# A change to a kernel

A Trainium2 kernel in raw Bass. Each change is traced through the code before it is run; then its result is given, and at the end why.

## The inputs

From the reference program:

~~~python
D_MODEL = 2048
BATCH = 1
SEQ = 256
DEPTH = 1
DEC_BATCH = 8
DEC_SEQ = 8
PAST_LEN = 2048
PAGE_SIZE = 128
HEAD_DIM = 128
N_HEADS = D_MODEL // HEAD_DIM
N_KV_HEADS = 4
GROUP = N_HEADS // N_KV_HEADS
KV_W = N_KV_HEADS * HEAD_DIM
CMP_LEN = 32
CMP_STRIDE = 16
CMP_SUB = CMP_LEN // CMP_STRIDE
CMP_HID = HEAD_DIM
SLC_LEN = 64
SLC_TOP = 16
N_LOCAL_BLOCKS = 2
WINDOW = 512
WIN_BLK = 128
SLC_Q_CHUNK = 64
CONV_DIM = D_MODEL
CONV_W = 3
D_FF = 4 * D_MODEL
N_KV_KINDS = 4
RMS_EPS = 1e-6
NEG = -1e30
SCALE = HEAD_DIM ** -0.5
W_IN_SPLITS = (N_HEADS * HEAD_DIM,) + (KV_W,) * 6 + (3 * N_HEADS,) + (CONV_DIM,) * 3 + (D_MODEL,) * 2
W_IN_COLS = sum(W_IN_SPLITS)
kernel_name = "nsa_shortconv_gated_hybrid_step"
~~~

The reference program's inputs, by name, type and shape:

~~~text
x_prompt: float32 [1, 256, 2048]
x_sample: float32 [8, 8, 2048]
c_prompt: float32 [1, 2048]
c_sample: float32 [8, 2048]
cache_nsa_kv: float32 [1, 160, 128, 4, 4, 128]
page_table: int32 [8, 16]
state_win_kv: float32 [1, 8, 512, 2, 4, 128]
state_conv: float32 [1, 8, 2, 2048]
w_ada: float32 [1, 2048, 12288]
b_ada: float32 [1, 12288]
norm1_g: float32 [1, 2048]
norm2_g: float32 [1, 2048]
w_in: float32 [1, 2048, 15408]
w_cmp_k1: float32 [1, 4096, 128]
w_cmp_k2: float32 [1, 128, 128]
pe_cmp_k: float32 [1, 32, 128]
w_cmp_v1: float32 [1, 4096, 128]
w_cmp_v2: float32 [1, 128, 128]
pe_cmp_v: float32 [1, 32, 128]
conv_w: float32 [1, 3, 2048]
conv_b: float32 [1, 2048]
w_attn_proj: float32 [1, 2048, 2048]
w_conv_proj: float32 [1, 2048, 2048]
w_out: float32 [1, 2048, 2048]
w_mlp1: float32 [1, 2048, 8192]
w_mlp2: float32 [1, 8192, 2048]
normf_g: float32 [2048]
~~~

## The kernel

This version passes the check below. Parts that the changes do not touch are left out, as marked.

~~~python
import concourse.bass as bass
from concourse import mybir
from contextlib import ExitStack
F32 = mybir.dt.float32
F32R = mybir.dt.float32r
I32 = mybir.dt.int32
ALU = mybir.AluOpType
ACT = mybir.ActivationFunctionType
AX = mybir.AxisListType
ds = bass.ds
P = 128
D = 2048
KT = D // P
NPR = 256
NB, NSTEP = 8, 8
# ... lines 16 to 18 left out
NH, NKV, GRP, HD = 16, 4, 4, 128
KVW = NKV * HD
PAST = 2048
PAGE = 128
NPAGE = PAST // PAGE
WIN = 512
CLEN, CSTR = 32, 16
NC_S = PAST // CSTR - 1
# ... lines 27 to 38 left out
T_WA, T_WO, T_MLP, T_END = 136, 152, 168, 296
EA_MC, EA_Q, EA_KV, EA_MA, EA_MLP = 0, 16, 32, 56, 72
ED_CONV, ED_WC, ED_WA, ED_WO, ED_MLP = 0, 48, 64, 80, 96
# ... lines 42 to 46 left out
NU = 8 * NKV
CREDIT = 8
TURNS = 4
class Steps:
    def __init__(self, eng, sem, first=0):
        self.eng, self.sem, self.base, self.k, self.regs = eng, sem, first, 0, []
# ... lines 53 to 58 left out
        for reg, per, k in self.regs:
# ... lines 60 to 67 left out
        reg, per, before = self.regs.pop()
        assert self.k == per, f"{self.sem}: {self.k} steps in an iteration, {per} stated"
        self.k = before + per * times
def build_step(nc, A):
    ctx = ExitStack()
    with ctx:
        def at(name, shape, offset, dt=F32):
            return nc.alloc_sbuf_tensor_at("sb_" + name, shape, dt, offset=offset)
        def sem(name):
            return ctx.enter_context(nc.semaphore(name))
        def dram(name, shape):
            return nc.dram_tensor("scratch_" + name, shape, F32, kind="Internal").ap()
        TOK = KT * NT * 4
        A_SMALL = 16512
        A_HI = A_SMALL + 11776
        A_LO = A_HI + TOK
        A_Q = A_LO + TOK
        A_KV = A_Q + TOK
        A_GA = A_KV + 24 * NT * 4
        A_MX = A_GA + TOK
        A_RING = A_MX + TOK + 256
        A_END = 229344
        used = [A_SMALL]
        def small(name, shape, dt=F32):
# ... lines 92 to 103 left out
        page_ids = small("page_ids", [1, NB * NPAGE], I32)
# ... lines 105 to 121 left out
        act_hi = at("act_hi", [P, KT, NT], A_HI, F32R)
        act_lo = at("act_lo", [P, KT, NT], A_LO, F32R)
# ... lines 124 to 172 left out
        gelu = at("gelu", [P, NKV * NC_S], A_T)
        kc_out = at("kc_out", [P, NKV, NC_S], A_T + 2048)
        vc_out = at("vc_out", [NC_S, NKV, P], A_T + 4096)
        assert A_KT + 4 * 8 * KEYS + 16384 <= A_HI + 98304 + 128 and A_T + 6144 <= A_MX
        A_T2 = A_RING + 65536
        w2 = at("w2", [P, 2, P], A_T2)
        rows_of = at("rows_of", [P, NB, 2, CSTR], A_T2 + 1024, I32)
        spread = at("spread", [NPAGE, P], A_T)
        page_f = at("page_f", [NPAGE, NB], A_T + 512)
# ... lines 182 to 186 left out
        A_P = A_RING + 32768
        A_X = A_GA
        w1p = [at(f"w1p{k}", [P, CSTR, P], A_X + 8192 * k) for k in range(2)]
        w2p = at("w2p", [P, 2, P], A_T2)
        gelu_p = at("gelu_p", [P, 2, NKV, NC_P], A_ROW)
        kv_ring = [at(f"kv_rows{k}", [P, 3, NKV, P], A_X + o) for k, o in enumerate((16384, 22528))]
        v_rows = [at(f"v_rows{k}", [P, 3, NKV, P], A_X + o) for k, o in enumerate((28672, 34816))]
        kind_rows = [kv_ring[0], kv_ring[1], kv_ring[0], v_rows[0], kv_ring[1], v_rows[1]]
        S_p = [at("S_p0", [P, 2, 2, P], A_X + 4096), at("S_p1", [P, 2, 2, NPR], A_X)]
        PT = at("PT_p", [P, 2, 4, P], A_X + 6144)
        PTc = at("PTc_p", [NC_P, 2, P], A_X + 10240)
        o_row = at("o_row", [P, 2, P], A_X + 11264)
        kc_p = at("kc_p", [P, NKV, NC_P], A_X + 12288)
        vc_p = at("vc_p", [NC_P, NKV, P], A_X + 12544)
        S_c = at("S_c", [P, 2, 8, NC_P], A_X + 14592)
        mxp, nmp, den, rr = (at(name, [P, 2, 8, 3], A_X + 15552 + 192 * k) for k, name in enumerate(("mxp", "nmp", "den_p", "rr_p")))
        ga_st = at("ga_st", [P, 4, NT], A_X + 16384)
        mask_p = at("mask_p", [P, NPR], A_T2 + 1024)
        mask_c = at("mask_c", [P, 2, NC_P], A_RBC + 2112)
# ... lines 206 to 227 stand in the diff
        grp = at("grp", [P, P], A_ROW + 160)
        z_s = at("z_s", [P, NSB], A_M + 7904)
        sc1 = at("sc1", [P, NSB], A_ROW + 672)
        sc2 = at("sc2", [P, NSB], A_M + 8224)
        selb = at("selb", [P, NSB], A_M + 8384)
        top8 = at("top8", [P, 8], A_M + 8544)
        st2 = [at("st0", [P, 20], A_M + 9152), at("st1", [P, 20], A_M + 9248)]
        og = at("og", [P, 4], A_M + 9344)
        os_row = at("os_row", [P, P], A_M + 8640)
        rowi = at("rowi", [P, 4], A_ROW + 832, I32)
        rowf = at("rowf", [P, 4], A_ROW + 864)
        coli = at("coli", [P, WIN + NSTEP], A_X + 22528, I32)
        colf = at("colf", [P, WIN + NSTEP], A_X + 24608)
        grpf = at("grpf", [P, P], A_X + 26688)
        assert A_M + 9728 <= A_END, (A_M + 9728, A_END)
# ... lines 243 to 245 left out
        cs_rows = at("cs_rows", [2 * NSEQ, KT, P], A_KV)
        rl = at("rl", [P, 4, NT], A_KV + 10240)
        rl2 = at("rl2", [P, 4, NT], A_KV + 10240 + 5120)
# ... lines 249 to 256 left out
        cache = A["cache_nsa_kv"][0].rearrange("g p k h d -> g p k (h d)")
        win = A["state_win_kv"][0].rearrange("b (c p) k h d -> b p c k (h d)", p=P)
        kc_d = dram("kc", [NB, P, NKV, NC_S])
        vc_d = dram("vc", [NB, NC_S, NKV, P])
# ... lines 261 to 309 left out
        s_chunk = sem("chunk_multiplied")
        s_ev_a = sem("tile_taken_out_act")
        s_ev_d = sem("tile_taken_out_dve")
# ... lines 313 to 343 left out
        s_sc = sem("unit_scores_done")
# ... lines 345 to 352 left out
        s_oev = sem("unit_out_stored")
        s_kd = [sem(f"sample_keys_loaded{i}") for i in range(6)]
        s_vd = [sem(f"sample_values_loaded{i}") for i in range(5)]
        s_ptr = sem("sample_probs_bank_turned")
        s_cexp = sem("sample_compressed_exps_done")
        s_kall = sem("all_new_rows_copied")
        s_cd = [sem("sample_compressed_keys_loaded0"), sem("sample_compressed_keys_loaded1")]
        s_cv = [sem("sample_compressed_values_loaded0"), sem("sample_compressed_values_loaded1")]
        s_ktr = sem("sample_keys_turned")
        s_ktev = [sem("sample_bank_copied_act"), sem("sample_bank_copied_dve")]
        s_hidh = sem("hidden_hi_ready")
        s_ssc = sem("sample_scores_done")
        s_sev = sem("sample_scores_copied")
        s_spv = sem("sample_values_summed")
        s_sel = sem("selection_step")
# ... lines 368 to 373 stand in the diff
        s_so = sem("sample_out_stored")
        s_sm = sem("sample_max_scaled")
        s_sot = sem("sample_out_turned")
        s_hid = sem("hidden_ready")
# ... lines 378 to 384 left out
        s_pass = [sem("passed_dve"), sem("passed_pe"), sem("passed_pool")]
# ... lines 386 to 425 left out
        def _(sp):
# ... lines 427 to 433 left out
            sp.dma_start(page_ids[:, :], A["page_table"].rearrange("(a b) n -> a (b n)", a=1)).then_inc(s_ids, 16)
# ... lines 435 to 479 left out
            def conv_panels(i):
                for half in range(2):
                    for k, col in enumerate((COL_U, COL_C, COL_B)):
# ... lines 483 to 499 left out
            def keys_load(b, c):
                for pg in range(4):
                    page = sp.value_load(page_ids[0:1, ds(b * NPAGE + 4 * c + pg, 1)], min_val=0, max_val=A["cache_nsa_kv"].shape[1] - 1)
                    if pg == 0 and (not isinstance(b, int) or b > 0):
                        sp.wait_ge(s_ktr, b * 20 + 4 * c - 16 + 2 * CREDIT)
                    sp.dma_start(krow[c][:, pg, :],
                                 cache[ds(page, 1), :, 2, :].rearrange("a p n -> p (a n)")).then_inc(s_kd[c], 16)
            def window_load(b, par):
                sp.dma_start(krow[4 + par][:, :, :], win[ds(b, 1), :, :, 0, :].rearrange("a p c n -> p (a c) n")).then_inc(s_kd[4 + par], 16)
            sp.wait_ge(s_w1pd, 4)
            sp.wait_ge(s_rev, 8)
            keys_load(0, 0)
# ... lines 512 to 519 stand in the diff
                for c in range(4):
                    keys_load(b, c)
                if not first:
                    sp.wait_ge(s_ktr, b * 20 - 20 + 2 * CREDIT)
                window_load(b, par)
            keys_and_window(1, 1, True)
            with sp.Fori(1, NB // 2) as i:
                for par in range(2):
                    keys_and_window(i * 2 + par, par)
# ... lines 529 to 537 stand in the diff
            sp.wait_ge(s_rowdma[0], 16 * 6)
            sp.wait_ge(s_rowdma[1], 16 * (3 + 2 + NB))
            sp.wait_ge(s_rowdma[2], 16 * (3 + 2 + NB))
            for part, tiles in enumerate((slice(0, 4), slice(4, KT))):
                sp.dma_start(ga[:, tiles, :], ga_d[:, tiles, :]).then_inc(s_gal[part], 16)
                sp.dma_start(mx[:, tiles, :], mx_d[:, tiles, :]).then_inc(s_mxl[part], 16)
            sp.wait_ge(s_so, NB + CREDIT)
            panel((T_WA, 2), w_attn[:, :, 256:512])
            with sp.Fori(1, 4) as i:
                for j in range(2):
                    panel((i * 4 + T_WA, 2 * j), w_attn[:, :, ds(i * 512 + 256 * j, 256)])
# ... lines 549 to 557 left out
            for tt in range(3):
                n = P if tt < 2 else NSM
                out = A["out_y_prompt"][0, P * tt:P * tt + P, :] if tt < 2 else A["out_y_sample"].rearrange("b s n -> (b s) n")
                for half, done in enumerate(s_fev):
                    sp.wait_ge(done, tt + 1)
# ... lines 563 to 570 left out
        def _(pool):
# ... lines 572 to 600 left out
            for q in range(T_ADA):
# ... lines 602 to 612 left out
                if q >= 8 and q % 2 == 0 and (q - 8) // 2 < NB:
                    b = (q - 8) // 2
                    pool.dma_start(A["out_win_sample"][0, b, 0:WIN - NSTEP].rearrange("t k h d -> t (k h d)"),
                                   A["state_win_kv"][0, b, NSTEP:WIN].rearrange("t k h d -> t (k h d)")).then_inc(s_win, 16)
# ... lines 617 to 641 left out
            def kind_store(k):
                pool.wait_ge(s_rev, 4 * k + 4)
                src, done = kind_rows[k], s_rowdma[(0, 1, 0, 2, 1, 2)[k]]
                if k < 4:
                    for tt in range(2):
                        pool.dma_start(A["out_kv_prompt"][0, 0, P * tt:P * tt + P, k], src[:, tt, :, :]).then_inc(done, 16)
                    pool.dma_start(A["out_kv_sample"][0].rearrange("b s k h d -> (b s) k h d")[:, k], src[0:NSM, 2, :, :]).then_inc(done, 16)
                else:
                    for tt in range(2):
                        pool.dma_start(A["out_win_prompt"][0, 0, P * tt:P * tt + P, k - 4], src[:, tt, :, :]).then_inc(done, 16)
                    for b in range(NB):
                        pool.dma_start(A["out_win_sample"][0, b, WIN - NSTEP:WIN, k - 4],
                                       src[NSTEP * b:NSTEP * b + NSTEP, 2, :, :]).then_inc(done, 16)
# ... lines 655 to 666 left out
            m.did(pool.iota(coli[:, :], pattern=[[1, WIN + NSTEP]], base=0, channel_multiplier=0))
# ... lines 668 to 684 left out
            def compressed_keys(b, par):
                pool.dma_start(kc_s[par][:, :, :], kc_d[ds(b, 1)].rearrange("a p h c -> p (a h) c")).then_inc(s_cd[par], 16)
            def compressed_values(b, par):
                pool.dma_start(vc_s[:, par], vc_d[ds(b, 1)].rearrange("a p h c -> p (a h) c")).then_inc(s_cv[par], 16)
            compressed_keys(0, 0)
            for t in range(16):
# ... lines 691 to 727 stand in the diff
            pool.dma_start(A["out_conv_prompt"][0, 0].rearrange("j (t p) -> j t p", p=P), cs_rows[0:2]).then_inc(s_win, 16)
            pool.dma_start(A["out_conv_sample"][0].rearrange("b j (t p) -> (b j) t p", p=P), cs_rows[2:18]).then_inc(s_win, 16)
        @block.scalar
        def _(act):
            fence = lambda: act.wait_ge(s_const, 1)
            act.sem_inc(s_sqt, CREDIT)
            act.sem_inc(s_ktev[0], CREDIT)
# ... lines 735 to 737 left out
            act.activation(keyT_hi[:, :, KVW:KEYS], ident[:, 0:8].rearrange("p (a c) -> p a c", a=4), ACT.Copy).then_inc(s_w1_hi, 1)
# ... lines 739 to 775 left out
            def group_hi(g):
                act.wait_ge(s_ht, g + 1)
                act.wait_ge(s_zt, g + 1)
                act.activation(act_hi[:, 4 * g:4 * g + 4, :], h_tmp[g % 2][:, :, :], ACT.Copy).then_inc(s_z, 1)
# ... lines 780 to 798 left out
            def keys_hi(b, k):
# ... lines 800 to 802 left out
                act.activation(keyT_hi[:, k % 4, 0:KVW], bank[k % 4][:, :], ACT.Copy).then_inc(s_kt_hi, 1)
# ... lines 804 to 839 left out
            def modulate_act(shift, n):
                for g in range(4):
# ... lines 842 to 844 left out
                    act.activation(act_hi[:, 4 * g:4 * g + 4, NPR:NT], sq[:, 4 * g:4 * g + 4, NPR:NT], ACT.Copy).then_inc(s_z, 1)
            def hi(i, per, t, ch):
                act.wait_ge(s_raw[(t // 2) % 2], i * (4 * per) + 16 * (t // 4 + 1))
                act.wait_ge(s_chunk, i * (2 * per) + 2 * t + ch - 3 + CREDIT)
                act.activation(w_hi[:, (2 * t + ch) % 4], raw[:, (t // 2) % 2, CH * ch:CH * ch + CH, P * (t % 2):P * (t % 2) + P],
                               ACT.Copy).then_inc(s_hi, 1)
# ... lines 851 to 870 left out
            def tile_done(i, t, per=4):
                act.wait_ge(s_chunk, i * (2 * per) + 2 * t + 2 + CREDIT)
# ... lines 873 to 876 left out
            def ev_conv(i, j):
                if j % 3 == 2:
                    ada_row_out(i * 4 + ADA_FIRST + j // 3)
                if j % 6 >= 4:
                    m = 2 * (j // 6) + j % 2
                    act.wait_ge(s_ev_d, i * 12 + ED_CONV + j + 1 + CREDIT)
# ... lines 883 to 907 left out
            act.wait_ge(s_ev_d, ED_WA + CREDIT)
# ... lines 909 to 972 left out
            def sample_act(a, b, n, par, more):
                bst, nst = st2[1 - par], st2[par]
                def keys_copy(pc, hd):
                    act.wait_ge(s_ktr, n * 20 + 4 * pc + hd + 1 + 2 * CREDIT)
# ... lines 977 to 983 left out
                def probs_copy(f):
                    act.wait_ge(s_ptr, b * 6 + f + 1)
                    act.wait_ge(s_spv, b * 5 + 2 * CREDIT)
                    act.activation(PTs[:, 4 * f:4 * f + 4, :], prob_bank(1 - par, f, n is None)[:, :].rearrange("p (k q) -> p k q", q=P),
# ... lines 988 to 1000 left out
                if n is not None:
                    act.wait_ge(s_sel, n * 12 + 3)
                    act.activation(C_s[:, 0:NC_S], bank[4][:, 0:NC_S], ACT.Exp, scale=SCALE, bias=nst[:, 3:4],
# ... lines 1004 to 1007 left out
                if n is not None:
                    act.wait_ge(s_selp, n * 3 + 1)
                    act.activation(PTcs[par][:, :], bank[4][0:NC_S, AT_C:AT_C + P], ACT.Copy).then_inc(s_cexp, 1)
                if b is not None:
                    exps(4)
                for k in range(3):
                    if b is not None:
                        probs_copy(2 * k)
                    if n is not None:
# ... lines 1017 to 1027 stand in the diff
            def ev_merged(i, j):
                kt = ds(i * 4 + j, 1)
                act.wait_ge(s_m, i * 4 + j + 1)
                act.wait_ge(s_h, 8)
                fence()
                act.activation(mx_hi[:, kt, :], mx[:, kt, :], ACT.Copy).then_inc(s_z, 1)
            dense_act(T_WA, 16, ev_merged)
            def ev_squares(norm, done):
                def ev(i, j):
                    act.wait_ge(s_xadd, i * 4 + j + 1 + done)
# ... lines 1038 to 1057 left out
            def mlp(f, last):
                def ev_hidden(i, j):
                    n = f * 32 + i * 4
                    act.wait_ge(s_chunk, n * 2 + 2 * (T_MLP + j) + 2 + CREDIT)
# ... lines 1062 to 1079 left out
        def _(pe):
            mm, tr = nc.tensor.matmul, nc.tensor.transpose
            pe.sem_inc(s_chunk, CREDIT)
            pe.sem_inc(s_ktr, 2 * CREDIT)
            pe.sem_inc(s_ssc, CREDIT)
            pe.sem_inc(s_spv, 2 * CREDIT)
            pe.sem_inc(s_sqp, CREDIT)
# ... lines 1087 to 1158 left out
            def ada_prod(loaded, kts, rhs, done, ev):
# ... lines 1160 to 1165 left out
                last.then_inc(done, 1)
# ... lines 1167 to 1238 left out
            def dense_pe(t0, n, x_hi, x_lo, own, prev=None, per=4, outer=None, groups=None, sem_groups=s_h, after=lambda i, j: None,
                         between=lambda i, j: None, written_out=False, banks=4):
                times = n // per
                taken, first = own
                def tiles(i):
                    for j in range(per):
                        t = t0 + j
                        step = i * per if outer is None else outer * 32 + i * 4
                        if not isinstance(i, int) or i * per + j >= banks:
                            pe.wait_ge(taken, first + i * per + j - banks + 1 + CREDIT)
                        elif prev is not None:
                            pe.wait_ge(prev[0], prev[1] + j - 3 + CREDIT)
                        for ch in range(2):
                            pe.wait_ge(s_lo, step * 2 + 2 * t + ch + 1 + CREDIT)
                            if isinstance(i, int) and j == 0 and groups and len(groups) == 2:
                                pe.wait_ge(sem_groups, groups[ch])
                            buf = (2 * t + ch) % 4
                            for k in range(CH):
                                kk = CH * ch + k
                                if isinstance(i, int) and j == 0 and groups and len(groups) == 4 and k % 4 == 0:
                                    pe.wait_ge(sem_groups, groups[kk // 4])
                                out = bank[t % banks][:, 0:NT]
                                mm(out, w_hi[:, buf, k, :], x_hi[:, kk, :], start=(kk == 0), stop=False)
                                mm(out, w_lo[:, buf, k, :], x_hi[:, kk, :], start=False, stop=False)
                                last = mm(out, w_hi[:, buf, k, :], x_lo[:, kk, :], start=False, stop=(kk == KT - 1))
                            last.then_inc(s_chunk, 1)
                            if ch == 0:
                                between(i, j)
                        after(i, j)
                tiles(0)
                if written_out:
                    for i in range(1, times):
                        tiles(i)
                else:
                    with pe.Fori(1, times) as i:
                        tiles(i)
# ... lines 1275 to 1280 left out
            dense_pe(T_WC, 16, z_hi, z_lo, (s_ev_d, ED_WC), (s_ev_d, ED_WC), groups=(8, 16), sem_groups=s_zl, after=ada_tile(16))
# ... lines 1282 to 1324 left out
            def kv_after(i, j):
# ... lines 1326 to 1330 left out
                elif t == 20:
                    pe.wait_ge(s_w2p, 32)
                    pe.wait_ge(s_gelu, 2 * NB + 1)
                    mm(bank[6][:, P:P + NKV * NC_P], w2p[:, 0, :], gelu_p[:, 0].rearrange("p h c -> p (h c)"), start=True, stop=True).then_inc(s_pe, 1)
# ... lines 1335 to 1340 left out
            def scores_p(m):
# ... lines 1342 to 1360 left out
                last.then_inc(s_sc, 1)
# ... lines 1362 to 1386 left out
            def head_turn(m):
                pe.wait_ge(s_orow, m + 1)
                if m:
                    pe.wait_ge(s_oev, m)
# ... lines 1391 to 1406 left out
            pe.wait_ge(s_oev, NU)
            pe.wait_ge(s_sel, 1)
            def sample_pe(a, b, n, par, more):
                def keys_turn(pc, h):
# ... lines 1411 to 1414 left out
                    for k in range(4):
                        last = tr(key_bank(n, par, pc, h)[:, P * k:P * k + P], krow[slot][:, k, P * h:P * h + P], ident[:, :])
                    last.then_inc(s_ktr, 1)
                def scores(pc):
# ... lines 1419 to 1421 left out
                    for h in range(NKV):
# ... lines 1423 to 1425 left out
                def probs_turn(f):
# ... lines 1427 to 1429 left out
                    for k in range(4 if f < 5 else 0):
                        src = S_s[:, 512 * f + P * k:512 * f + P * k + P] if f < 4 else W_s[:, P * k:P * k + P]
                        last = tr(turned[:, P * k:P * k + P], src, ident[:, :])
                    if f == 5:
                        tr(turned[0:NSTEP, 0:P], S_s[:, PAST:PAST + NSTEP], ident[:, :])
                        last = tr(turned[0:NSTEP, P:2 * P], W_s[:, WIN:WIN + NSTEP], ident[:, :])
                    last.then_inc(s_ptr, 1)
                def weigh(br, probs, values, start, stop):
                    for h in range(NKV):
                        last = mm(bank[5][32 * h:32 * h + 32, P * br:P * br + P], probs[:, 32 * h:32 * h + 32], values[:, P * h:P * h + P],
                                  start=start, stop=stop)
                    return last
# ... lines 1442 to 1449 stand in the diff
                    if k == 0:
                        for f in (4, 5):
                            pe.wait_ge(s_ktev[f % 2], prob_banks_before(q, f, drained) + 1 + CREDIT)
# ... lines 1453 to 1460 stand in the diff
                    pe.wait_ge(s_new, n * 2 + 2)
                    pe.wait_ge(s_cd[par], n * 8 + (16, 8)[par])
                    for keys_of, c0, cn in ([kc_s[par][:, h, :] for h in range(NKV)], 0, NC_S), \
                            ([knew[par][:, h, :] for h in range(NKV)], P, NSTEP), \
                            ([knew[par][:, 8 + h, :] for h in range(NKV)], P + NSTEP, NSTEP):
                        for h in range(NKV):
# ... lines 1467 to 1482 left out
                if n is not None:
                    pe.wait_ge(s_cexp, n * 2 + 1)
                    tr(bank[4][0:NC_S, AT_C:AT_C + P], C_s[:, 0:NC_S], ident[:, :]).then_inc(s_selp, 1)
                    scores(0)
                    pe.wait_ge(s_cexp, n * 2 + 2)
                    mm(bank[4][:, AT_Z:AT_Z + NSB], PTcs[par][:, :], selw[0:NC_S, :], start=True, stop=True).then_inc(s_selp, 1)
# ... lines 1489 to 1494 left out
                if b is not None:
# ... lines 1496 to 1498 left out
                    weigh(0, PTcs[1 - par][:, :], vc_s[:, 1 - par].rearrange("p h d -> p (h d)"), True, True)
# ... lines 1500 to 1515 left out
                        scores(1 + c)
                    if b is not None and c < 2:
                        probs_turn(2 * c + 2)
                        probs_turn(2 * c + 3)
# ... lines 1520 to 1526 stand in the diff
                    mm(bank[7][0:n, tt:tt + 1], sqa[:, P * tt:P * tt + n], ones[:, 0:1], start=True, stop=True)
                return mm(bank[7][NSM:P, 2:3], sqa[:, 0:NSM], ones[:, 0:1], start=True, stop=True)
            def token_roots():
                pe.wait_ge(s_nsum, 7)
# ... lines 1531 to 1534 left out
            dense_pe(T_WO, 16, mx_hi, mx_lo, (s_ev_d, ED_WO), (s_ev_d, ED_WO), groups=(16, 24))
            pe.wait_ge(s_sqp, 17 + CREDIT)
            token_sums().then_inc(s_nsum, 1)
            pe.wait_ge(s_ev_d, ED_MLP + CREDIT)
# ... lines 1539 to 1557 left out
            def mlp(f, last):
                dense_pe(T_MLP, 16, act_hi, act_lo, (s_ev_a, f * 16 + EA_MLP), (s_ev_d, f * 16 + ED_MLP), outer=f, groups=(25, 26, 27, 28))
                dense_pe(T_MLP + 16, 16, hid_hi, hid_lo, (s_ev_d, f * 16 + ED_MLP), (s_ev_a, f * 16 + EA_MLP + 16), outer=f, sem_groups=s_hid,
                         groups=(f * 16 + 8 + CREDIT, f * 16 + 16 + CREDIT), after=final_after if last else lambda i, j: None, written_out=last)
# ... lines 1562 to 1568 left out
        def _(dve):
            for c in (s_cmp_st[0], s_cmp_st[1], s_lo, s_ev_a, s_ev_d, s_mxm, s_ktev[1], s_sev, s_so, s_hid):
                dve.sem_inc(c, CREDIT)
# ... lines 1572 to 1678 left out
            def keys_lo(b, k):
                dve.wait_ge(s_kt_hi, b * N_STEP + k + 1)
                V.tensor_tensor(keyT_lo[:, k % 4, 0:KVW], bank[k % 4][:, :], keyT_hi[:, k % 4, 0:KVW].bitcast(F32), ALU.subtract).then_inc(s_kt_ev, 1)
            def compressed_copy(b, kind):
                dve.wait_ge(s_cmp_o, b * 2 + kind + 1)
                dve.wait_ge(s_cmp_st[kind], b * 16 + CREDIT)
                if kind == 0:
                    V.tensor_copy(kc_out[:, :, :], bank[7][:, 0:NKV * NC_S].rearrange("p (h c) -> p h c", h=NKV)).then_inc(s_cmp_ev, 1)
                else:
                    V.tensor_copy(vc_out[:, :, :], bank[7][0:NC_S, :].rearrange("p (h d) -> p h d", h=NKV)).then_inc(s_cmp_ev, 1)
# ... lines 1689 to 1722 left out
            def lo(i, per, t, ch):
                dve.wait_ge(s_hi, i * (2 * per) + 2 * t + ch + 1)
                buf = (2 * t + ch) % 4
                V.tensor_tensor(w_lo[:, buf], raw[:, (t // 2) % 2, CH * ch:CH * ch + CH, P * (t % 2):P * (t % 2) + P],
                                w_hi[:, buf].bitcast(F32), ALU.subtract).then_inc(s_lo, 1)
            def modulate(shift, z0):
# ... lines 1729 to 1734 left out
                def low(g):
# ... lines 1736 to 1740 left out
                    V.tensor_tensor(act_lo[:, k4, NPR:NT], sq[:, k4, NPR:NT], act_hi[:, k4, NPR:NT].bitcast(F32), ALU.subtract).then_inc(s_h, 1)
# ... lines 1742 to 1782 left out
            def tile_done(i, t, per=4):
                dve.wait_ge(s_chunk, i * (2 * per) + 2 * t + 2 + CREDIT)
# ... lines 1785 to 1789 left out
            def ev_conv(i, j):
# ... lines 1791 to 1793 left out
                dve.wait_ge(s_ev_d, i * 12 + ED_CONV + j + CREDIT)
                if kind == 0:
                    tile_done(i, T_CONV + j, 12)
                    V.tensor_copy(u_sb[:, m, :], ps[:, 0:NT]).then_inc(s_ev_d, 1)
                elif kind == 1:
# ... lines 1799 to 1801 left out
                    V.tensor_tensor(up_s[:, m, :, 2:NSTEP + 2], ps[:, NPR:NT].rearrange("p (b s) -> p b s", b=NB),
                                    u_sb[:, m, NPR:NT].rearrange("p (b s) -> p b s", b=NB), ALU.mult).then_inc(s_ev_d, 1)
                    dve.wait_ge(s_ev_d, i * 12 + ED_CONV + j + 1 + CREDIT)
# ... lines 1805 to 1807 left out
                else:
# ... lines 1809 to 1818 left out
                    V.tensor_tensor(z_sb[:, m, :], y_sb[:, m, :], ps[:, 0:NT], ALU.mult).then_inc(s_ev_d, 1)
# ... lines 1820 to 1829 left out
            def ev_wc(i, j):
# ... lines 1831 to 1833 left out
                V.tensor_copy(mx[:, ds(i * 4 + j, 1), :], bank[j][:, 0:NT].unsqueeze(1)).then_inc(s_ev_d, 1)
# ... lines 1835 to 1843 left out
            dve.wait_ge(s_ev_d, ED_WA + CREDIT)
# ... lines 1845 to 1860 left out
            for t in range(24):
# ... lines 1862 to 1864 left out
                if t == 22:
                    dve.wait_ge(s_pe, 1)
                    V.tensor_copy(kc_p[:, :, :], bank[6][:, P:P + NKV * NC_P].rearrange("p (h c) -> p h c", h=NKV)).then_inc(s_cpp, 1)
                elif t == 23:
                    dve.wait_ge(s_pe, 2)
                    V.tensor_copy(vc_p[:, :, :], bank[7][0:NC_P, :].rearrange("p (h d) -> p h d", h=NKV)).then_inc(s_cpp, 1)
# ... lines 1871 to 1874 left out
            def scores_out_p(m):
# ... lines 1876 to 1878 left out
                if u == 0:
                    dve.wait_ge(s_sc, m + 1)
# ... lines 1881 to 1888 left out
                dve.wait_ge(s_sc, m + 1)
# ... lines 1890 to 1915 left out
            def store_p(m):
                h, u, qt = m // 8, m % 8, m % 2
                dve.wait_ge(s_otr, m + 1)
                V.tensor_copy(qo[:, GRP * h + u // 2, P * qt:P * qt + P], bank[3][:, 0:P]).then_inc(s_oev, 1)
# ... lines 1920 to 1950 left out
            def new_rows(n, par):
                V.tensor_scalar(q_s[par][:, :].rearrange("p (h s) -> p h s", h=NH), qo[:, :, ds(n * NSTEP + NPR, NSTEP)], 1.0, None, ALU.mult).then_inc(s_new, 1)
                V.tensor_scalar(knew[par][:, :, :], k_new_all[:, :, ds(n * NSTEP, NSTEP)], 1.0, None, ALU.mult).then_inc(s_new, 1)
            for t in range(16):
                if t == 9:
                    V.tensor_copy(k_new_all[:, :, :], kv[:, 8:24, NPR:NT]).then_inc(s_kall, 1)
                    dve.wait_ge(s_kall, 1)
# ... lines 1958 to 1971 left out
            dve.wait_ge(s_chunk, 2 * T_WA + CREDIT)
            def sample_dve(a, b, n, par, more):
                bst, nst = st2[1 - par], st2[par]
                def keys_out(pc, hd):
                    dve.wait_ge(s_ktr, n * 20 + 4 * pc + hd + 1 + 2 * CREDIT)
                    dve.wait_ge(s_ssc, n * 6 + (pc if pc >= 2 else 0) + CREDIT)
                    V.tensor_copy(kT[:, pc % 2, hd, :], key_bank(n, par, pc, hd)[:, :]).then_inc(s_ktev[1], 1)
                def scores_out(pc):
# ... lines 1980 to 1986 left out
                    else:
                        V.tensor_tensor(W_s[:, 0:WIN], bank[2][:, :], mask_w[:, 0:WIN], ALU.add).then_inc(s_sev, 1)
                def part_max(pc):
                    dve.wait_ge(s_sev, n * 5 + pc + 1 + CREDIT)
                    V.tensor_reduce(nst[:, 12 + pc:13 + pc], S_s[:, 512 * pc:512 * pc + 512 + (NSTEP if pc == 3 else 0)], AX.X, ALU.max).then_inc(s_pm, 1)
                def probs_copy(f):
                    dve.wait_ge(s_ptr, b * 6 + f + 1)
                    if f < 5:
                        dve.wait_ge(s_spv, b * 5 + 2 * CREDIT)
                        V.tensor_copy(PTs[:, 4 * f:4 * f + 4, :], prob_bank(1 - par, f, n is None)[:, :].rearrange("p (k q) -> p k q", q=P)).then_inc(s_ktev[1], 1)
                    else:
                        V.tensor_copy(PTn[:, :, :], prob_bank(1 - par, f, n is None)[0:NSTEP, 0:2 * P].rearrange("p (k q) -> p k q", q=P)).then_inc(s_ktev[1], 1)
                def pick(k, op):
                    dve.wait_ge(s_sel, n * 12 + 5 + k)
                    dve.sem_inc(s_pass[0], 1)
# ... lines 2002 to 2008 left out
                if n is not None:
                    keys_out(0, 3)
                    dve.wait_ge(s_ssc, n * 6 + 1 + CREDIT)
                    V.tensor_reduce(nst[:, 0:1], bank[4][:, 0:NC_S], AX.X, ALU.max).then_inc(s_sel, 1)
# ... lines 2013 to 2018 left out
                if a is not None:
                    dve.wait_ge(s_spv, a * 5 + 5 + 2 * CREDIT)
# ... lines 2021 to 2060 left out
                if n is not None:
                    seq(V.tensor_tensor(S_s[:, PAST:PAST + NSTEP], bank[4][:, P:P + NSTEP], mask_n[:, :], ALU.add))
                    seq(V.tensor_tensor(W_s[:, WIN:WIN + NSTEP], bank[4][:, P + NSTEP:P + 2 * NSTEP], mask_n[:, :], ALU.add))
# ... lines 2064 to 2072 left out
                if n is not None:
                    if more:
# ... lines 2075 to 2081 left out
            def sample_dve_steps():
# ... lines 2083 to 2085 left out
                    step.enter(i, 14)
                    sample_dve(i * 2, i * 2 + 1, i * 2 + 2, 0, True)
                    sample_dve(i * 2 + 1, i * 2 + 2, i * 2 + 3, 1, True)
                    step.leave(NB // 2 - 2)
# ... lines 2090 to 2100 stand in the diff
            for c in range(2):
                lo(0, 4, T_WA + 1, c)
            def ev_wa(i, j):
                kt = ds(i * 4 + j, 1)
# ... lines 2105 to 2107 left out
                tile_done(i, T_WA + j)
                V.tensor_tensor(ga[:, kt, :], ga[:, kt, :], bank[j][:, 0:NT].unsqueeze(1), ALU.mult).then_inc(s_ev_d, 1)
                dve.wait_ge(s_ev_d, i * 4 + ED_WA + j + 1 + CREDIT)
# ... lines 2111 to 2113 left out
            dense_dve(T_WA, 16, ev_wa, written_out=True)
# ... lines 2115 to 2126 left out
            def ev_add(gate, t0, outer=None, norm=None):
                def ev(i, j):
# ... lines 2129 to 2131 left out
                    else:
                        dve.wait_ge(s_chunk, outer * 64 + i * 8 + 2 * (t0 + j) + 2 + CREDIT)
                    seq(V.tensor_tensor(tmp_s[:, :].rearrange("p (b s) -> p b s", b=NB), bank[j][:, NPR:NT].rearrange("p (b s) -> p b s", b=NB),
                                        gate[:, kt, 1:NSEQ].rearrange("p a b -> p (a b)").unsqueeze(2).to_broadcast([P, NB, NSTEP]), ALU.mult))
                    V.scalar_tensor_tensor(out=x1[:, kt, 0:NPR], in0=bank[j][:, 0:NPR].unsqueeze(1), scalar=gate[:, kt, 0:1].rearrange("p a c -> p (a c)"),
                                           in1=x1[:, kt, 0:NPR], op0=ALU.mult, op1=ALU.add).then_inc(s_ev_d, 1)
# ... lines 2138 to 2204 left out
def kernel(**inputs):
# ... lines 2206 to 2210 left out
    arrays, A = {}, {}
    for name in _INS:
        a = _np.ascontiguousarray(inputs[name])
        arrays[f"in_{name}"] = a
        A[name] = nc.dram_tensor(f"in_{name}", a.shape, _mybir.dt.from_np(a.dtype), kind="ExternalInput").ap()
    for name, shape in _OUTS:
        A[f"out_{name}"] = nc.dram_tensor(f"res_{name}", shape, _mybir.dt.float32, kind="ExternalOutput").ap()
# ... lines 2218 to 2220 left out
~~~

## The check

Each version is built for the chip and then run in the instruction-level simulator with its race detector on. The run must end, and the outputs must be finite and agree with the reference within bounds. A version can fail by a data race, a semaphore race, a deadlock, NaN or inf, wrong values, a read of memory that it has not written, or a refusal by the build. The simulator fills memory that was never written with NaN and refuses most reads of bytes that still belong to an earlier tile.

## Change 1, to the kernel above

~~~diff
--- before.py
+++ after.py
@@ -206,22 +206,22 @@
         vis = at("vis", [P, 2], A_RBC + 2240)
         assert A_X + 40960 <= A_RING and A_RBC + 2248 <= A_ROW and A_T2 + 2048 <= A_END
         A_S = A_HI
-        krow = [at(f"krow{i}", [P, 4, KVW], o) for i, o in enumerate((A_KV, A_RING, A_RING + 8192, A_X + 8192, A_KV + 18432, A_X + 28672))]
+        krow = [at(f"krow{i}", [P, 4, KVW], o) for i, o in enumerate((A_KV, A_RING, A_RING + 8192, A_S + 8192, A_KV + 18432, A_X + 28672))]
         kT = at("kT", [P, 2, NKV, 512], A_S + 24576)
-        vrow = [at(f"vrow{i}", [P, 4, KVW], o) for i, o in enumerate((A_S, A_X, A_S + 8192, A_S + 16384, A_KV + 10240))]
+        vrow = [at(f"vrow{i}", [P, 4, KVW], o) for i, o in enumerate((A_S, A_X, A_X + 8192, A_S + 16384, A_KV + 10240))]
         k_new_all = at("k_new_all", [P, 16, NSM], A_X + 24576)
-        S_s = at("S_s", [P, PAST + NSTEP], A_RING + 24576)
-        W_s = at("W_s", [P, WIN + NSTEP], A_RING + 24576 + 8224)
-        C_s = at("C_s", [P, P], A_RING + 24576 + 8224 + 2080)
-        PTs = at("PTs", [P, 20, P], A_RING + 35392)
-        PTn = at("PTn", [NSTEP, 2, P], A_RING + 45632)
-        PTcs = [at("PTcs0", [NC_S, P], A_RING + 46656), at("PTcs1", [NC_S, P], A_KV + 26624)]
-        kc_s = [at("kc_s0", [P, NKV, NC_S], A_KV + 8192), at("kc_s1", [P, NKV, NC_S], A_RING + 47168)]
-        vc_s = at("vc_s", [NC_S, 2, NKV, P], A_RING + 51232)
+        S_s = at("S_s", [P, PAST + NSTEP], A_RING + 23104)
+        W_s = at("W_s", [P, WIN + NSTEP], A_RING + 16384)
+        C_s = at("C_s", [P, P], A_RING + 16384 + 2080)
+        PTs = at("PTs", [P, 20, P], A_RING + 36864)
+        PTn = at("PTn", [NSTEP, 2, P], A_RING + 47104)
+        PTcs = [at("PTcs0", [NC_S, P], A_RING + 48128), at("PTcs1", [NC_S, P], A_KV + 26624)]
+        kc_s = [at("kc_s0", [P, NKV, NC_S], A_KV + 8192), at("kc_s1", [P, NKV, NC_S], A_X + 22528)]
+        vc_s = at("vc_s", [NC_S, 2, NKV, P], A_RING + 53248)
         A_M = A_RING + 55328
         q_s = [at("q_s0", [P, P], A_X + 21504), at("q_s1", [P, P], A_KV + 27136)]
         knew = [at("knew0", [P, 16, NSTEP], A_X + 22016), at("knew1", [P, 16, NSTEP], A_KV + 27648)]
-        vnew = [at("vnew0", [NSTEP, 2, KVW], A_M + 1024), at("vnew1", [NSTEP, 2, KVW], A_RING + 20480)]
+        vnew = [at("vnew0", [NSTEP, 2, KVW], A_M + 2016), at("vnew1", [NSTEP, 2, KVW], A_RING + 19008)]
         mask_w = at("mask_w", [P, WIN + NSTEP], A_RBC)
         mask_n = at("mask_n", [P, NSTEP], A_RBC + 2080)
         selw = at("selw", [P, NSB], A_ROW)
@@ -368,6 +368,7 @@
         s_selp = sem("selection_products")
         s_sexp = sem("sample_exps_done")
         s_new = sem("new_rows_copied")
+        s_vlast = [sem("last_values_loaded"), sem("last_window_values_loaded")]
         s_vn = [sem(f"new_values_loaded{i}") for i in range(2)]
         s_pm = sem("sample_part_max_done")
         s_os = sem("sample_branches_mixed")
@@ -512,8 +513,10 @@
             sp.wait_ge(s_lo, 2 * (T_WA - 2) + CREDIT)
             keys_load(0, 1)
             keys_load(0, 2)
-            sp.wait_ge(s_oev, NU)
+            sp.wait_ge(s_chunk, 2 * T_WA + CREDIT)
             keys_load(0, 3)
+            sp.wait_ge(s_sc, NU)
+            sp.wait_ge(s_kall, 1)
             window_load(0, 0)
             sp.wait_ge(s_sel, 1)
             def keys_and_window(b, par, first=False):
@@ -529,9 +532,9 @@
             sp.wait_ge(s_ktr, 20 * (NB - 1) + 12 + 2 * CREDIT)
             sp.dma_start(raw[:, 0, :, :], w_attn[:, :, 0:256]).then_inc(s_raw[0], 16)
             sp.wait_ge(s_ktr, 20 * NB + 2 * CREDIT)
-            sp.wait_ge(s_spv, 5 * (NB - 1) + 2 + 2 * CREDIT)
-            sp.wait_ge(s_vd[3], 64 * NB)
-            sp.wait_ge(s_vd[4], 16 * NB)
+            sp.wait_ge(s_spv, 5 * (NB - 1) + 3 + 2 * CREDIT)
+            sp.wait_ge(s_vlast[0], 64)
+            sp.wait_ge(s_vlast[1], 16)
             for done in s_gast:
                 sp.wait_ge(done, 64)
             sp.wait_ge(s_oev, NU)
@@ -691,37 +694,57 @@
                 gate_store(t)
             pool.wait_ge(s_lo, 2 * T_WA + CREDIT)
             pool.wait_ge(s_ids, 16)
-            pool.wait_ge(s_oev, NU)
             pool.wait_ge(s_chunk, 2 * T_WA + CREDIT)
             pool.wait_ge(s_kall, 1)
             def compressed(b, par):
                 compressed_keys(b, par)
                 compressed_values(b, par)
+            def value_pages(b, c, place, done):
+                for pg in range(4):
+                    page = pool.value_load(page_ids[0:1, ds(b * NPAGE + 4 * c + pg, 1)], min_val=0, max_val=A["cache_nsa_kv"].shape[1] - 1)
+                    pool.dma_start(place[:, pg, :], cache[ds(page, 1), :, 3, :].rearrange("a p n -> p (a n)")).then_inc(done, 16)
+            def new_values(b, par):
+                pool.dma_start(vnew[par][:, 0, :], A["out_kv_sample"][0, ds(b, 1), :, 3].rearrange("a s h d -> (a s) (h d)")).then_inc(s_vn[par], 16)
+                pool.dma_start(vnew[par][:, 1, :], A["out_win_sample"][0, ds(b, 1), WIN - NSTEP:WIN, 1].rearrange("a s h d -> (a s) (h d)")).then_inc(s_vn[par], 16)
+            def window_values(b, place, done):
+                pool.dma_start(place[:, :, :], win[ds(b, 1), :, :, 1, :].rearrange("a p c n -> p (a c) n")).then_inc(done, 16)
             def values(b, par, more):
                 for c in range(4):
-                    for pg in range(4):
-                        page = pool.value_load(page_ids[0:1, ds(b * NPAGE + 4 * c + pg, 1)], min_val=0, max_val=A["cache_nsa_kv"].shape[1] - 1)
-                        if pg == 0:
-                            pool.wait_ge(s_spv, b * 5 + c - 4 + 2 * CREDIT)
-                            pool.sem_inc(s_pass[2], 1)
-                            if c == 0 and more:
-                                compressed(b + 1, 1 - par)
-                        pool.dma_start(vrow[c][:, pg, :],
-                                       cache[ds(page, 1), :, 3, :].rearrange("a p n -> p (a n)")).then_inc(s_vd[c], 16)
+                    pool.wait_ge(s_spv, b * 5 + c - 4 + 2 * CREDIT)
+                    pool.sem_inc(s_pass[2], 1)
+                    if c == 0 and more:
+                        compressed(b + 1, 1 - par)
+                    value_pages(b, c, vrow[c], s_vd[c])
                 pool.wait_ge(s_spv, b * 5 + 2 * CREDIT)
                 pool.sem_inc(s_pass[2], 1)
-                pool.dma_start(vnew[par][:, 0, :], A["out_kv_sample"][0, ds(b, 1), :, 3].rearrange("a s h d -> (a s) (h d)")).then_inc(s_vn[par], 16)
-                pool.dma_start(vnew[par][:, 1, :], A["out_win_sample"][0, ds(b, 1), WIN - NSTEP:WIN, 1].rearrange("a s h d -> (a s) (h d)")).then_inc(s_vn[par], 16)
-                pool.dma_start(vrow[4][:, :, :], win[ds(b, 1), :, :, 1, :].rearrange("a p c n -> p (a c) n")).then_inc(s_vd[4], 16)
+                new_values(b, par)
+                window_values(b, vrow[4], s_vd[4])
+            def last_values(b, par):
+                pool.wait_ge(s_ktr, 20 * b + 4 + 2 * CREDIT)
+                value_pages(b, 3, krow[0], s_vlast[0])
+                window_values(b, krow[4], s_vlast[1])
+                for c in range(3):
+                    pool.wait_ge(s_spv, b * 5 + c - 4 + 2 * CREDIT)
+                    pool.sem_inc(s_pass[2], 1)
+                    value_pages(b, c, vrow[c], s_vd[c])
+                new_values(b, par)
+            value_pages(0, 0, vrow[0], s_vd[0])
+            value_pages(0, 3, vrow[3], s_vd[3])
+            pool.wait_ge(s_sc, NU)
+            window_values(0, vrow[4], s_vd[4])
             compressed_values(0, 0)
+            pool.wait_ge(s_oev, NU)
+            value_pages(0, 1, vrow[1], s_vd[1])
+            value_pages(0, 2, vrow[2], s_vd[2])
             pool.wait_ge(s_rowdma[2], 16 * (3 + 2 + NB))
-            values(0, 0, True)
+            new_values(0, 0)
+            compressed(1, 1)
             values(1, 1, True)
             with pool.Fori(1, NB // 2 - 1) as i:
                 for par in range(2):
                     values(i * 2 + par, par, True)
             values(NB - 2, 0, True)
-            values(NB - 1, 1, False)
+            last_values(NB - 1, 1)
             pool.wait_ge(s_m, 16)
             pool.dma_start(x1[:, :, :], x_d).then_inc(s_xld1, 16)
             pool.wait_ge(s_fin, 4)
@@ -1017,11 +1040,12 @@
                         keys_copy(2 + k, 0)
                         keys_copy(2 + k, 2)
             sample_steps(act, sample_act)
+            hi(0, 4, T_WA, 0)
             act.wait_ge(s_spv, 5 * NB + 2 * CREDIT)
             act.wait_ge(s_so, NB + CREDIT)
             for g in range(4):
-                if g >= 2:
-                    hi(0, 4, T_WA, g - 2)
+                if g == 2:
+                    hi(0, 4, T_WA, 1)
                 act.activation(act_hi[:, 4 * g:4 * g + 4, :], qo[:, 4 * g:4 * g + 4, :], ACT.Copy).then_inc(s_z, 1)
             for c in range(2):
                 hi(0, 4, T_WA + 1, c)
@@ -1442,8 +1466,11 @@
                 def weigh_chunk(q, c, k, drained):
                     if k == 0:
                         pe.wait_ge(s_ktev[c % 2], prob_banks_before(q, c, drained) + 1 + CREDIT)
-                        pe.wait_ge(s_vd[c], q * 64 + 64)
-                    last = weigh(1, PTs[:, 4 * c + k, :], vrow[c][:, k, :], c == 0 and k == 0, False)
+                        if drained and c == 3:
+                            pe.wait_ge(s_vlast[0], 64)
+                        else:
+                            pe.wait_ge(s_vd[c], q * 64 + 64)
+                    last = weigh(1, PTs[:, 4 * c + k, :], (krow[0] if drained and c == 3 else vrow[c])[:, k, :], c == 0 and k == 0, False)
                     if k == 3:
                         last.then_inc(s_spv, 1)
                 def weigh_rest(q, k, drained):
@@ -1453,8 +1480,11 @@
                         pe.wait_ge(s_vn[par], q * 16 + (32, 16)[par])
                         pe.sem_inc(s_pass[1], 1)
                         weigh(1, PTn[:, 0, :], vnew[par][:, 0, :], False, True)
-                        pe.wait_ge(s_vd[4], q * 16 + 16)
-                    weigh(2, PTs[:, 16 + k, :], vrow[4][:, k, :], k == 0, False)
+                        if drained:
+                            pe.wait_ge(s_vlast[1], 16)
+                        else:
+                            pe.wait_ge(s_vd[4], q * 16 + 16)
+                    weigh(2, PTs[:, 16 + k, :], (krow[4] if drained else vrow[4])[:, k, :], k == 0, False)
                     if k == 3:
                         weigh(2, PTn[:, 1, :], vnew[par][:, 1, :], False, True).then_inc(s_spv, 1)
                 if n is not None:
@@ -1520,7 +1550,7 @@
                 if n is not None:
                     scores(4)
             sample_steps(pe, sample_pe)
-            dense_pe(T_WA, 16, act_hi, act_lo, (s_ev_d, ED_WA), groups=(6, 8))
+            dense_pe(T_WA, 16, act_hi, act_lo, (s_ev_d, ED_WA), groups=(5, 6, 7, 8))
             def token_sums():
                 for tt in range(3):
                     n = P if tt < 2 else NSM
@@ -2090,11 +2120,12 @@
                 sample_dve(NB - 4, NB - 3, NB - 2, 0, True)
                 sample_dve(NB - 3, NB - 2, NB - 1, 1, False)
                 sample_dve(NB - 2, NB - 1, None, 0, False)
+                lo(0, 4, T_WA, 0)
                 sample_dve(NB - 1, None, None, 1, False)
             sample_dve_steps()
             for g in range(4):
-                if g >= 2:
-                    lo(0, 4, T_WA, g - 2)
+                if g == 2:
+                    lo(0, 4, T_WA, 1)
                 dve.wait_ge(s_z, 20 + g + 1)
                 k4 = slice(4 * g, 4 * g + 4)
                 V.tensor_tensor(act_lo[:, k4, :], qo[:, k4, :], act_hi[:, k4, :].bitcast(F32), ALU.subtract).then_inc(s_h, 1)
~~~

### Trace

**Step 1. The hunks.**
- Layout: `krow[3]` and `vrow[2]` swap places. `W_s`, `C_s`, `S_s`, `PTs`, `PTn`, `PTcs0`, `kc_s1`, `vc_s`, `vnew0` and `vnew1` move.
- `s_vlast`: two new semaphores.
- SP start: `keys_load(0, 3)` waits on `s_chunk`, `window_load(0, 0)` on `s_sc` and `s_kall`.
- SP end: `s_spv` bound 2 becomes 3, and `s_vlast` replaces `s_vd[3]`, `s_vd[4]`.
- Pool: sample 0's values load piecemeal. Sample 7 uses `last_values`, with `krow[0]` and `krow[4]` as value buffers.
- ACT and DVE: chunk 0 of `T_WA` is split early (`hi`, `lo`).
- PE: drained weighs read `krow[0]` and `krow[4]`; groups become (5, 6, 7, 8).

**Step 2. Byte map.** With NT = 320, TOK = 20480 and A_S = A_HI.
- A_S: `vrow0` 0..8192, `krow3` ..16384, `vrow3` ..24576, `kT` ..40960. This ends at A_Q.
- A_X: `vrow1` 0..8192, `vrow2` ..16384, `ga_st` ..21504, `q_s0` ..22016, `knew0` ..22528, `kc_s1` 22528..24560, `k_new_all` 24576..28672, `krow5` ..36864.
- A_RING: `krow1`, `krow2` 0..16384, `W_s` ..18464, `C_s` ..18976, `vnew1` 19008..23104, `S_s` ..31328, hole, `PTs` 36864..47104, `PTn` ..48128, `PTcs0` ..48640, hole, `vc_s` 53248..57344.

A_M is A_RING+55328, so does `vc_s` run into A_M? It covers A_M..A_M+2016, and `vnew0` now starts exactly there and ends at A_M+6112. The first other printed A_M tensor is `z_s` at A_M+7904. Old `vnew0` began at A_M+1024, so a resident of the first 1024 bytes is conceivable. None is printed, and lines 243 to 245 are left out.

**Step 3. `kc_s1` over old data.** It lies inside `coli` (22528..24608) and `kv_rows1`. The writer is `compressed(1, 1)` on Pool, after `pool.wait_ge(s_kall, 1)`. The `k_new_all` copy that raises `s_kall` itself overwrites `colf` and the last 32 bytes of `coli`, so it must follow the mask work. The `coli` iota already wrote over `kv_rows1`, so its store must be drained by then; the wait is in left-out lines. At the far end `mx` (A_X+20480 on) is reloaded after `s_ktr` 160+16. PE reads `kc_s1` for n = 7 in that same iteration. The window turns that raise 160 are n = 7's last, and matmuls complete in program order.

**Step 4. Early first loads.** `vrow0`, `vrow3` and `krow3` overwrite `act_hi` and `act_lo`. Both loaders wait on `s_chunk` 2*T_WA+8, which means the last dense matmul before T_WA is complete. While those operands were live, prompt attention could not use the same bytes, and the printed prompt buffers lie outside A_S. `vrow4` covers kv tiles 8 to 14.4 and `krow4` tiles 14.4 to 20.8. The prompt keys are read by `scores_p`, whose last matmul raises `s_sc`; NU = 32 units are waited for. The sample columns are closed by `s_kall`. `vc_s[:, 0]` after `s_sc` lands in the `w_lo` range, free once the chunks are done. `vrow1` and `vrow2` cover `S_p`, `PT`, `o_row`, `vc_p` and `S_c`; these two follow `pool.wait_ge(s_oev, NU)`.

Does dropping SP's `s_oev` wait expose `krow5`, over `v_rows0` and `v_rows1`? Its first load follows `keys_load(1, c)`, whose waits need `s_ktr` 20 and more. Real turns occur only behind PE's own `pe.wait_ge(s_oev, NU)`. That closes it for the readers in attention.

**Step 5. Value counts.** Sample 0 puts 64 on each of `s_vd[0..3]`, 16 on `s_vd[4]` and 32 on `s_vn[0]`. PE asks q*64+64, q*16+16 and 32. Sample 1 chunk 0 waits `s_spv` 5+0-4+16 = 17, the first real increment. A middle sample, b = 4, c = 3: 20+3-4+16 = 35, which is sample 3's chunk 3. Sample 7: chunks 0 to 2 wait 31, 32, 33 (+16). Its `vnew1` was last read by sample 5, finished at 30. `s_vn[1]` reaches 4*32 = 128 = 7*16+16.

**Step 6. `last_values` in key buffers.** The wait is `s_ktr` 144+16. `krow0` is turned for sample 7 at 140+4. `krow4` belongs to even samples, and sample 6's window turns end at 140. SP loads no later keys into either. Drained weighs wait `s_vlast` 64 and 16, matching four page DMAs and one window DMA. A DMA's data has landed once its full 16 arrives. The page-wait order cannot lock: 144 is reached while n = 7, b = 6, and sample 6's values are issued before `last_values`. Sample 7's compressed load is issued in `values(6)`.

Can anything overwrite `krow0` before the weigh? `cs_rows` shares A_KV. Later DVE work follows `s_spv` 7*5+5, and ACT work follows `s_spv` 40. Pool's x1 load waits `s_m` 16.

**Step 7. SP's tail.** `ga` covers A_X..20480, so it overwrites `vrow1` and now `vrow2`. Chunk 2 of sample 7 is `s_spv` 35+3, the new bound. `raw[:, 0]` spans only `krow1` and `krow2`, both turned at 152. `raw[:, 1]`, which holds `W_s`, `S_s` and `vnew1`, is loaded by `panel((T_WA, 2), ...)` behind `s_so`.

**Step 8. Early split.** Chunk index 272 % 4 = 0. `w_hi[:, 0]` is A_RING+32768..36864, between `S_s` and `PTs`. `w_lo[:, 0]` is 49152..53248, between `PTcs0` and `vc_s`. Buffer 1 hits `PTs` and `vc_s`, but both second writes stay behind `s_spv` 40 (DVE through `s_z`). `w_lo[:, 2]` is exactly `vnew0`, which sample 6 was last to use.

Could the early `lo` lock? DVE waits for `hi` before `sample_dve(NB - 1, None, None, ...)`. `hi` stands after all of `sample_steps(act, sample_act)`. DVE's work for b = 7 is already issued, so exps and probabilities can finish. The danger is an ACT branch on `a` that waits for DVE's last mixing. No `a` test is seen in the printed part of `sample_act`. DVE credits `s_so`, and the mixing operands look like DVE's. Lines 988 to 1000 are left out, so this stays a risk. `hi` needs `raw[0]`, hence only `s_ktr` 152.

**Step 9. Groups and passes.** Old groups (6, 8) imply a base of 4, so 5 to 8 are one group each. kk 0, 4, 8, 12 wait in turn. DVE issues `lo(.., 1)` after g = 1, before PE's chunk 1 needs g = 2, so there is no cycle. `s_h` 5 follows all sample work on DVE, covering banks 0 to 3. `s_pass[2]` gets fewer increments, but no printed line waits on it. The new matmul operands are SBUF F32 rows like the old ones.

**Step 10. Weighing.** No printed line yields a fault. The riskiest new access is the load of last values into `krow[0]` and `krow[4]`, closed by `pool.wait_ge(s_ktr, 20 * b + 4 + 2 * CREDIT)`. What remains is an unseen ACT wait causing a deadlock through the early `lo`, then an unseen tensor at A_M giving a race. The forecast is a pass.

Verdict before the run: it passes the check (chance of passing: 75 in 100).

### Result

The version passed the check. It also gave the right result on a Trainium2 chip.

## Why change 1 passed

A near version failed with a data race:

~~~text
RaceCondition: Single-core race (core 0)
WRITE(sb_kc_s1_176) without proper synchronization with prior op WRITE(sb_vnew0_182) that updates new_values_loaded0 to 16, but this WRITE only waited on new_values_loaded0 >= 0. Both are SDMA packets (numbered per (queue, engine) ring, over the whole run, in the order their producers registered them): prior is packets on SWDGE queue 0 (qPoolDynamic) engines 0,1,2,3,4,5,6,7 (#403 on engine 0); current is packets on SWDGE queue 0 (qPoolDynamic) engines 0,1,2,3,4,5,6,7,8,9,10,11,12,13,14,15 (#405 on engine 0): the two DMAs spray these bytes over their engines differently (or the simulator does n [cut]
[cut]
~~~

From that version to this one:

~~~diff
--- before.py
+++ after.py
@@ -217,10 +217,10 @@
         PTn = at("PTn", [NSTEP, 2, P], A_RING + 47104)
         PTcs = [at("PTcs0", [NC_S, P], A_RING + 48128), at("PTcs1", [NC_S, P], A_KV + 26624)]
-        kc_s = [at("kc_s0", [P, NKV, NC_S], A_KV + 8192), at("kc_s1", [P, NKV, NC_S], A_RING + 57344)]
+        kc_s = [at("kc_s0", [P, NKV, NC_S], A_KV + 8192), at("kc_s1", [P, NKV, NC_S], A_X + 22528)]
         vc_s = at("vc_s", [NC_S, 2, NKV, P], A_RING + 53248)
         A_M = A_RING + 55328
         q_s = [at("q_s0", [P, P], A_X + 21504), at("q_s1", [P, P], A_KV + 27136)]
         knew = [at("knew0", [P, 16, NSTEP], A_X + 22016), at("knew1", [P, 16, NSTEP], A_KV + 27648)]
-        vnew = [at("vnew0", [NSTEP, 2, KVW], A_M + 1024), at("vnew1", [NSTEP, 2, KVW], A_RING + 19008)]
+        vnew = [at("vnew0", [NSTEP, 2, KVW], A_M + 2016), at("vnew1", [NSTEP, 2, KVW], A_RING + 19008)]
         mask_w = at("mask_w", [P, WIN + NSTEP], A_RBC)
         mask_n = at("mask_n", [P, NSTEP], A_RBC + 2080)
~~~

The easiest break is byte placement on Pool's queue, where `new_values(0, 0)` is directly followed by `compressed(1, 1)` with no wait between. In this version `vnew0` takes A_M+2016..A_M+6112, `kc_s1` takes A_X+22528..A_X+24560, and `vc_s` ends at A_RING+57344, which is A_M+2016. None of the three overlap, so those DMAs need no order.

In the near version `kc_s1` stood at A_RING+57344, that is A_M+2016..A_M+4048. `vnew0` stood at A_M+1024..A_M+5120. Every byte of `kc_s1`'s range on partitions 0 to 7 was therefore shared. The message names this pair: the `kc_s1` write had waited only for `new_values_loaded0 >= 0`, and both writes were on SWDGE queue 0. The DMA page states the deciding rule: DMAs on one queue are not ordered in completion; only the full semaphore increment is.

By the same arithmetic, near `vnew0` also shared A_M+1024..A_M+2016 with `vc_s`, inside its second half, which `compressed_values(1, 1)` writes. No printed message names that pair. The new start A_M+2016 removes it as well.

The new `kc_s1` place lies over `coli`. The `k_new_all` copy overwrites `colf` and 32 bytes of `coli`, and Pool waits for it at `pool.wait_ge(s_kall, 1)`.

The trace in hindsight. Step 2 decided it: the byte map puts `kc_s1`, `vc_s` and `vnew0` on separate ranges. Step 3 covered what `kc_s1` now lies over. Two doubts rested on left-out lines: a resident of the first A_M bytes (step 2), and an ACT wait that could lock with the early `lo` (step 8). The check's pass and the right result on the chip show no failure from either. Step 3 left the `kv_rows1` store's drain to unseen lines; the check reported no race there. The trace did not single out the adjacent pair `new_values(0, 0)` and `compressed(1, 1)`, though its map closes it.

To carry over. When buffers at hand-set offsets are moved, add up each one's end in bytes, across differently named bases such as A_RING and A_M, and compare it with every buffer that a neighbouring DMA on the same queue fills, since issue order there does not order completion.
